# A change to a kernel

A Trainium2 kernel in raw Bass. Each change is traced through the code before it is run; then its result is given, and at the end why.

## The inputs

From the reference program:

~~~python
D_MODEL = 1024
BATCH = 1
SEQ = 512
DEPTH = 1
MIX_WIDTH = D_MODEL
DA_HEADS = 4
DA_QK_DIM = 64
DA_V_DIM = 2 * DA_QK_DIM
DA_WIDTH = DA_HEADS * DA_V_DIM
RET_HEADS = 4
RET_QK_DIM = 64
RET_V_DIM = 2 * RET_QK_DIM
RET_WIDTH = RET_HEADS * RET_V_DIM
Q_BLOCK = 128
RET_CHUNK = 128
EPS = 1e-6
DA_Q_COLS = DA_HEADS * 2 * DA_QK_DIM
DA_K_COLS = DA_HEADS * 2 * DA_QK_DIM
DA_V_COLS = DA_WIDTH
DA_G_COLS = DA_WIDTH
RET_Q_COLS = RET_HEADS * RET_QK_DIM
RET_K_COLS = RET_HEADS * RET_QK_DIM
RET_V_COLS = RET_WIDTH
RET_G_COLS = RET_WIDTH
IN_WIDTH = DA_Q_COLS + DA_K_COLS + DA_V_COLS + DA_G_COLS + RET_Q_COLS + RET_K_COLS + RET_V_COLS + RET_G_COLS
CONV_WIDTH = D_MODEL
CONV_K = 3
N_Q_HEADS = 16
N_KV_HEADS = 4
HEAD_DIM = 64
ATTN_WIDTH = N_Q_HEADS * HEAD_DIM
KV_WIDTH = N_KV_HEADS * HEAD_DIM
WINDOW = 128
BLOCK = 128
N_BRANCHES = 2
NEG_INF = -1e30
IN_COLS = sum(IN_SIZES)
SPLIT_POINTS = tuple(int(c) for c in np.cumsum(IN_SIZES)[:-1])
_drawn_inputs = setup_inputs
def setup_inputs(seed=0):
    out = dict(first_inputs(seed))
    for name, value in second_inputs(seed + 1).items():
        if name != "x":
            out[name + "_2"] = value
    return out
def setup_inputs(seed=0):
    import zlib
    import numpy as np
    out = dict(_drawn_inputs(seed))
    spreads = {}
    factors = {'norm_w': 3.102,
     'q_norm_w': 8.0,
     'k_norm_w': 8.0,
     'lambda_q1': 64.0,
     'lambda_q2': 3.71,
     'lambda_k2': 5.695,
     'subln_w': 8.0,
     'q_norm_g_2': 39.417,
     'k_norm_g_2': 33.595,
     'sinks_2': 64.0,
     'gate_b_2': 64.0,
     'norm_g_2': 3.589}
    for name, (base, spread) in spreads.items():
        noise = np.random.default_rng([zlib.crc32(name.encode()), seed]).standard_normal(out[name].shape)
        drawn = base * np.exp(spread * noise) if base else spread * noise
        out[name] = __import__('jax').numpy.asarray(drawn.astype(out[name].dtype))
    for name, factor in factors.items():
        out[name] = (out[name] * factor).astype(out[name].dtype)
    return out
~~~

## The kernel

This version passes the check below. Parts that the changes do not touch are left out, as marked.

~~~python
from contextlib import ExitStack
import concourse.bass as bass
from concourse import mybir
F32 = mybir.dt.float32
F32R = mybir.dt.float32r
I32 = mybir.dt.int32
ALU = mybir.AluOpType
ACT = mybir.ActivationFunctionType
AXX = mybir.AxisListType.X
P = 128
S = 512
ST = S // P
D = 1024
KC = D // P
EPS = 1e-6
# ... lines 16 to 18 left out
DA_HEADS = 4
# ... lines 20 to 92 left out
            (NAT, [("w_out", 0)]), (NAT, [("w_out", 512)]),
            (NAT, [("w_in_2", K2)]), (NAT, [("w_in_2", Q2)]), (NAT, [("w_in_2", Q2 + 512)]),
            (TRA, [("w_in_2", Z2 + P * j) for j in range(4)]),
            (TRA, [("w_in_2", Z2 + 512 + P * j) for j in range(4)])][u]
    if u < U_COUT:
        t = u - U_CONV
        return TRA, [("w_in_2", c + P * t) for c in (CV, CC, CB, CZ)]
    return TRA, [("w_conv_out_2", P * (4 * (u - U_COUT) + j)) for j in range(4)]
UNIT = [unit_columns(u) for u in range(UNITS)]
NATURAL_BEFORE = [sum(UNIT[v][0] == NAT for v in range(u)) for u in range(UNITS)]
# ... lines 103 to 110 stand in the diff
SO_HI_AT = ((AOUT - 1, 0), (AOUT - 1, 1), (AOUT, 0), (AOUT, 1))
SO_LOW_AT = ((AOUT, 0), (AOUT, 1), (AOUT + 1, 1), (AOUT + 2, 1))
XS_HOOKS = (7, 7, 8, 9)
XD_HOOKS = (10, 11, 12, 13, 14, 15, 16, 18)
TURNS = [("KT", U_Q, 0, 3), ("QT", U_V, 0, 4), ("KT2", U_Q20, 0, 3), ("QT2", U_Q21, 0, 3), ("QT2", U_Z0, 4, 4)]
def steps_after(n, half):
    out = []
    i = 2 * n + half
    if i == 0:
        out.append(("XT", 2))
# ... lines 121 to 141 left out
    for kind, unit, first, later in TURNS:
        j = 2 * (n - 4 * unit) + half - later
        if 0 <= j < 4:
            out.append((kind, first + j))
    i = 2 * (n - 4 * U_KV) + half
    out += [("XS", s) for s in range(ST) if XS_HOOKS[s] == i]
    if i in XD_HOOKS:
        out.append(("XD", XD_HOOKS.index(i)))
    if (n, half) == (4 * U_RQK + 1, 0):
        out.append(("DECAYS", 0))
# ... lines 152 to 157 stand in the diff
        out.append(("TW", g - 2))
    if 0 <= g < DA_STEPS:
        out.append(("S", g))
    if 1 <= g < DA_STEPS + 1:
        out.append(("W", g - 1))
    if 3 <= g < DA_STEPS + 3 and g % ST == (ST - 1 + 3) % ST:
        out.append(("AN", (g - 3) // ST))
# ... lines 165 to 173 stand in the diff
            out += [("KV", h), ("RS", h)]
        if 1 <= h < RET_HEADS + 1:
            out.append(("RA", h - 1))
    finals = {21: 0, 22: 1, 23: 2, 25: 3, 27: 4, 29: 5, 32: 6, 34: 7}
    if g in finals:
        out.append(("F", finals[g]))
    if g - 1 in finals:
        out.append(("FL", finals[g - 1]))
    if g in RET_NORMS:
        out.append(("RB", RET_NORMS.index(g)))
# ... lines 184 to 219 left out
def build(nc, a):
    with ExitStack() as ctx:
        def sb(name, shape, dt=F32, stack=ctx):
            return stack.enter_context(nc.sbuf_tensor(name, shape, dt))
        def sem(name):
            return ctx.enter_context(nc.semaphore(name))
# ... lines 226 to 250 left out
        rs_v = sb("rs_v", [P, 32]); rs_y = sb("rs_y", [P, 32]); rs_t = sb("rs_t", [P, 32])
# ... lines 252 to 263 left out
        one = ExitStack()
        scoring = ExitStack()
        q_stack = sb("q_stack", [P, 2 * DA_HEADS, S], F32R, stack=scoring)
        scoring.close()
        rk_own = sb("rk_own", [P, RET_HEADS, S], stack=one)
        q_decT = sb("q_decT", [P, RET_HEADS, S], stack=one)
# ... lines 270 to 272 left out
        va = sb("va", [P, ST, 512], stack=one)
        rqk = sb("rqk", [P, ST, 512], stack=one)
        prob = sb("prob", [P, 2, 2, S], stack=one)
# ... lines 276 to 278 left out
        rqT = sb("rqT", [P, 2, S], stack=one)
        sq = sb("sq", [P, S], stack=one)
        th = sb("th", [P, S], stack=one)
        rs_row_1 = sb("rs_row_1", [P, S], stack=one)
        o_raw = sb("o_raw", [P, 4, ST, P], stack=one)
        vr = sb("vr", [P, ST, 512], stack=one)
        gT = sb("gT", [P, KC, S], stack=one)
        mix_hi = sb("mix_hi", [P, KC, S], F32R, stack=one)
        mix_lo = sb("mix_lo", [P, KC, S], F32R, stack=one)
        k_hi2, k_lo2 = mix_hi, mix_lo
        table = sb("table", [P, 2, TAB], stack=one)
        diff = sb("diff", [P, TAB], stack=one)
        k_decay = sb("k_decay", [P, ST, RET_HEADS, 2, HD], stack=one)
        dmat = sb("dmat", [P, RET_HEADS, P], stack=one)
        decays = sb("decays", [P, 2, RET_HEADS, P], stack=one)
        lam_s = sb("lam_s", [P, 2], stack=one); lam_e = sb("lam_e", [P, 2], stack=one); neg_lam = sb("neg_lam", [P, 1], stack=one)
        first_use = sb("first_use", [P, 1], stack=one)
        lam_j = sb("lam_j", [P, HD], stack=one)
# ... lines 297 to 302 stand in the diff
        rec = sb("rec", [P, 8, 2], stack=one); lam_rec = sb("lam_rec", [P, 2, 1], stack=one)
        one.close()
        stage = prob[:].rearrange("p a b s -> p (a b) s")
        two = ExitStack()
        x1 = sb("x1", [P, ST, D], stack=two)
        gating = ExitStack()
        gT2 = sb("gT2", [P, KC, S], stack=gating)
        gating.close()
        part = sb("part", [P, KC, S], stack=two)
        convolved = ExitStack()
# ... lines 313 to 434 left out
        def halves(c):
            return (slice(0, HD), slice(HD, P))[::1 - 2 * c]
# ... lines 437 to 442 left out
        score = ctx.enter_context(nc.psum_tensor("score", [P, 2, S], F32))
# ... lines 444 to 469 left out
        dec_abs = sem("dec_abs"); dec_exp = sem("dec_exp")
        lam_sum = sem("lam_sum"); lam_exp = sem("lam_exp")
        weights_ready = sem("weights_ready")
        sq_done = sem("sq_done"); sq_used = sem("sq_used")
        heads_done = sem("heads_done")
        qk_hi_done = sem("qk_hi_done")
        qk2_hi_done = sem("qk2_hi_done")
        t_done = sem("t_done"); t_free = sem("t_free")
        scores_done = sem("scores_done"); score_read = sem("score_read")
        neg_max = sem("neg_max"); exp_done = sem("exp_done"); weight_done = sem("weight_done")
# ... lines 480 to 486 stand in the diff
        th_done = sem("th_done"); mix_hi_done = sem("mix_hi_done"); mixed = sem("mixed")
        scores2 = sem("scores2"); score2_copied = sem("score2_copied"); score2_read = sem("score2_read"); neg_max2 = sem("neg_max2")
        exp2_done = sem("exp2_done"); weight2_done = sem("weight2_done")
        rec2_done = sem("rec2_done")
        v2_hi_done = sem("v2_hi_done"); pT_done = sem("pT_done"); pT_hi_done = sem("pT_hi_done"); pT_split = sem("pT_split")
        av2_done = sem("av2_done")
        o2_low = sem("o2_low")
        o2_summed = sem("o2_summed")
        o2_gated = sem("o2_gated")
        o2_split = sem("o2_split"); yc_done = sem("yc_done"); merged = sem("merged")
        cv_zero = sem("cv_zero")
        act_chain = sem("act_chain"); dve_chain = sem("dve_chain"); pool_chain = sem("pool_chain")
# ... lines 499 to 537 left out
        def _(sp):
# ... lines 539 to 559 left out
            for i in range(1, 4):
                cols_i = slice(256 * i, 256 * i + 256)
# ... lines 562 to 579 left out
            def load_x_again(i):
                if i == 0:
                    sp.wait_ge(av_done, DA_STEPS + RET_HEADS)
                h, pair = divmod(i, 2)
                tiles, columns = slice(2 * pair, 2 * pair + 2), slice(512 * h, 512 * h + 512)
                sp.dma_start(x1[:, tiles, columns],
                             a["x"][0, 256 * pair:256 * pair + 256, columns].rearrange("(t p) d -> p t d", p=P)).then_inc(x_again[h], 16)
# ... lines 587 to 604 left out
                    sp.dma_start(a["out"][0, t * P:(t + 1) * P, col * 512:(col + 1) * 512],
                                 x1[:, t, col * 512:(col + 1) * 512]).then_inc(out_written, 16)
            sp.wait_ge(out_written, 16 * 2 * ST)
        @block.gpsimd
        def _(pool):
            pool.memset(ident[:], 0.0).then_inc(pool_chain, 1)
            pool.wait_ge(pool_chain, 1)
            pool.affine_select(out=ident[:], in_=ident[:], compare_op=ALU.not_equal, fill=1.0, base=0,
                               pattern=[[-1, P]], channel_multiplier=1).then_inc(setup, 1)
            pool.iota(table[:, 0, :].bitcast(I32), pattern=[[1, TAB]], base=-CENTRE, channel_multiplier=-1).then_inc(setup, 1)
# ... lines 615 to 624 stand in the diff
                raw, hi, _ = ring(n)
# ... lines 626 to 631 stand in the diff
                    blocks = blocks[:1]
                pool.wait_ge(pT_hi_done, m + 1)
                if m:
                    pool.wait_ge(av2_done, m)
                for c, (op, base, pattern, step) in enumerate(blocks):
                    pool.affine_select(out=pT_hi[:, c, :, :], in_=pT[:, 0, :, :], compare_op=op, fill=0.0,
                                       base=base, pattern=pattern, channel_multiplier=step)
                pool.wait_ge(pT_done, m + 1)
                for c, (op, base, pattern, step) in enumerate(blocks):
                    last = pool.affine_select(out=pT_lo[:, c, :, :], in_=pT[:, 1, :, :], compare_op=op, fill=0.0,
# ... lines 642 to 673 left out
            pool.wait_ge(raw_landed[0], 16)
            pool.tensor_scalar(w_hi[:, 0, 512:D], w_raw[:, 0, 512:D], 1.0, 1.0, ALU.mult, ALU.mult).then_inc(hi_done, 1)
            for n in range(1, SLOTS - 1):
                round_piece(n)
            for n in range(GATES):
                for half in range(2):
                    if half == 1:
                        for m in ROUNDED_AT.get(n, ()):
                            if not AOUT <= m < COUT:
                                round_piece(m)
# ... lines 684 to 689 stand in the diff
                    if SO_SUM_AT[i] == n:
                        attended_sum(i)
                if n in SUM_AT:
                    gather(SUM_AT.index(n))
            for m in ROUNDED_AT[GATES]:
                round_piece(m)
            for n in LOW_BY_DMA:
                gather_low(n)
        @block.scalar
        def _(act):
# ... lines 700 to 702 left out
            def done(ins):
                chain[0] += 1
                ins.then_inc(act_chain, 1)
                act.wait_ge(act_chain, chain[0])
            def take_xt(m):
# ... lines 708 to 711 left out
                act.activation(x_raw[b][0][:, c, :], xt_banks[c % 4], ACT.Copy, scale=norm_cols[:, m:m + 1]).then_inc(xt_hi_done, 1)
# ... lines 713 to 718 left out
            act.activation(first_use[:], ident[:, 0:1], ACT.Copy)
# ... lines 720 to 728 left out
            def distance_table(h):
                act.activation(table[:, h % 2, :], diff[:], ACT.Abs, scale=2.0 ** (-8.0 * (h + 1) / DA_HEADS)).then_inc(distance_done, 1)
            def round_out(n):
                raw, hi, _ = ring(n)
                act.wait_ge(raw_landed[slot_of(n)], 16 * landings(n))
                wait_room(act, n)
                act.activation(hi, raw, ACT.Copy).then_inc(out_hi_done, 1)
            def round_block(n):
                raw, hi, _ = ring(n)
                act.wait_ge(raw_landed[slot_of(n)], 16 * landings(n))
                wait_room(act, n)
                act.activation(hi, raw, ACT.Copy).then_inc(block_hi_done, 1)
                if n in LOW_BY_DMA:
                    act.wait_ge(block_hi_done, n - ROUNDED_BY_ACT + 1)
                    act.activation(ring(n)[2], hi.bitcast(F32), ACT.Copy, scale=-1.0).then_inc(minus_done, 1)
            def take_first(c):
# ... lines 745 to 748 left out
                act.activation(u_sum, gate_banks[7 * c % 8], ACT.Copy).then_inc(u_copied, 1)
            def take_first_out(pair):
# ... lines 751 to 754 left out
                act.activation(u_sum, out_bank(7 * pair), ACT.Copy).then_inc(out_first, 1)
            def take_tanh(c, r):
                act.wait_ge(combined, 7 * c + COMBINED[(S4, A22)[r]])
                for h in range(2):
                    for g in range(2):
                        t = KC * g + c + 4 * h
                        x = logit[:, r, h, g, :]
                        last = act.activation(x, x, ACT.Tanh, bias=half_b[:, t:t + 1], scale=0.5 - h)
                last.then_inc(logits_done, 1)
            def round_merged(c, r):
                act.wait_ge(gated, 6 * c + 3 * r + 3)
                act.activation(pair_of(m_hi, c, r)[:, r:2, :], pair_of(part, c, r)[:, r:2, :], ACT.Copy).then_inc(m_hi_done, 1)
            def gate_step(x):
# ... lines 768 to 784 left out
                if PRODUCTS + 1 <= x < PRODUCTS + 3:
                    for k in (2 * (x - PRODUCTS - 1), 2 * (x - PRODUCTS - 1) + 1):
                        act.wait_ge(s_summed, k + 1)
                        for t in (k, k + 4):
                            act.activation(s_hi[:, t, :], part[:, t, :], ACT.Copy).then_inc(s_hi_done, 1)
            last_tanh = ()
            def take_low(m):
# ... lines 792 to 794 left out
                for odd in range(2):
                    act.activation(o2_sum[odd * HD:(odd + 1) * HD, :, :], o2_heads(slice(HD, P), odd), ACT.Copy).then_inc(o2_low, 1)
            def take_retention(m):
                act.wait_ge(rt_done, m + 1)
                if m == 0:
                    act.wait_ge(halves_set, 4)
                if m == 2:
                    act.wait_ge(av_done, DA_STEPS)
                if m < 2:
                    for c in range(2):
                        last = act.activation(rk_own[:, 2 * m + c, :], score[:, m % 2, :], ACT.Copy, scale=half_of[:, c:c + 1])
                else:
                    last = act.activation(rqT[:, m - 2, :], score[:, m % 2, :], ACT.Copy)
                last.then_inc(rt_free, 1)
            for n in range(PIECES):
                for half in range(2):
                    for kind, m in STEPS[(n, half)]:
                        if kind == "RT":
                            take_retention(m)
                    for u, j in tiles_done(n, half):
# ... lines 815 to 818 left out
                        if u in (U_K, U_Q):
# ... lines 820 to 824 left out
                            act.activation(stage[:, j, :], b, ACT.Copy, scale=rs_x[:, 0, j:j + 1]).then_inc(evacuated[j], 1)
                        elif u == U_V:
                            act.wait_ge(t_done, T_USE[("KT", 3)] + 1)
                            act.activation(va[:, j, :], b, ACT.Copy, scale=rs_x[:, 0, j:j + 1]).then_inc(evacuated[j], 1)
                        elif u == U_RQK:
                            act.wait_ge(t_done, T_USE[("KT", 3)] + 1)
                            act.activation(rqk[:, j, 0:256], b[:, 0:256], ACT.Copy, scale=rs_x[:, 0, j:j + 1])
                            act.activation(rqk[:, j, 256:512], b[:, 256:512], ACT.Copy, scale=rs_k[:, j:j + 1]).then_inc(evacuated[j], 1)
                        elif u == U_RV:
                            act.activation(vr[:, j, :], b, ACT.Copy, scale=rs_x[:, 0, j:j + 1]).then_inc(evacuated[j], 1)
                        elif u in (U_GA, U_GR):
# ... lines 836 to 839 left out
                            act.activation(th[:], gT[:, g, :], ACT.Tanh, scale=0.5).then_inc(th_done, 1)
                        elif u in (U_O0, U_O1):
# ... lines 842 to 845 left out
                            act.activation(sq[:], x1[:, j, h * 512:(h + 1) * 512], ACT.Square,
                                           accum_out=ssq_half[:, j, h:h + 1]).then_inc(ssq_done, 1)
                        elif u == U_KV:
                            act.wait_ge(rs_done, 2)
                            done(act.activation(stage2[:, j, 0:256], b[:, 0:256], ACT.Copy, scale=rs_x[:, 1, j:j + 1]))
                            act.activation(v2[:, j, :, 0, :],
                                                b[:, 256:512].rearrange("p (h d) -> p h d", h=KV_HEADS),
                                                ACT.Copy, scale=rs_x[:, 1, j:j + 1]).then_inc(v2_hi_done, 1)
                            square(sq2[:, 0:256], stage2[:, j, 0:256])
                        elif u in (U_Q20, U_Q21):
# ... lines 856 to 858 left out
                            act.activation(held[:, j, :], b, ACT.Copy, scale=rs_x[:, 1, j:j + 1]).then_inc(evacuated[j], 1)
                            wait_evacuated(act, u, j)
                            square(sq2[:], held[:, j, :])
                        elif U_CONV <= u < U_COUT and j == 0:
                            if u > U_CONV:
                                wait_evacuated(act, u - 1, 1)
                            act.activation(vt[:], b, ACT.Copy).then_inc(evacuated[0], 1)
                        else:
                            if u >= U_COUT:
                                t = 4 * (u - U_COUT) + j
                                act.wait_ge(out_combined, OUT_PIECES)
                                act.activation(part[:, t, :], b, ACT.Copy, scale=0.5).then_inc(evacuated[j], 1)
# ... lines 871 to 876 left out
                            act.activation(th2[:], b, ACT.Tanh, scale=0.5).then_inc(th_done, 1)
                    if n == FINAL + 2 * A11 + 1:
                        wait_block(act, A11, half)
                        act.wait_ge(combined, 7 * PAIRS)
                        act.activation((th2, acc)[half][:], block_banks[0][half], ACT.Copy).then_inc(p1_copied, 1)
                    if n >= GATES and half == 1:
                        gate_step(n - GATES)
                    if (n, half) in SO_HI_AT:
                        product, after_sums = ((S2, 3), (S1, 1), (S4, 4), (S3, 2))[SO_HI_AT.index((n, half))]
                        act.wait_ge(so_summed, after_sums)
                        act.activation(sum_of_attended(product)[0], raw_sum(product), ACT.Copy).then_inc(so_hi_done, 1)
# ... lines 888 to 892 left out
                    if half == 1 and COUT + 2 <= n < COUT + 6:
                        q = n - COUT - 2
                        act.wait_ge(sx_summed, (4, 6, 8, 10)[q])
                        act.activation(quarter(sx_hi, *SX_AT[q]), quarter(sx, *SX_AT[q]), ACT.Copy).then_inc(sx_hi_done, 1)
                    if (n, half) in ((4 * U_K + 3, 1), (4 * U_Q + 3, 1)):
                        for j in range(ST):
                            wait_evacuated(act, n // 4, j)
                            square((sq, th)[j % 2][:], stage[:, j, :], 2)
                    for kind, m in STEPS[(n, half)]:
# ... lines 902 to 906 left out
                        elif kind == "RS_ROW":
                            act.wait_ge(rs_turned, m + 1)
                            act.activation(rs_row_1[:], bank_o[:], ACT.Copy).then_inc(rs_row_done, 1)
                        elif kind == "XS":
                            act.wait_ge(rs_done, 2)
                            act.activation(xs[:, :, m * P:(m + 1) * P], x1[:, m, :].rearrange("p (k d) -> p k d", k=KC),
                                           ACT.Copy, scale=rs_x[:, 1, m:m + 1]).then_inc(xs_done, 1)
                        elif kind == "XD":
                            act.wait_ge(xd_done, m + 1)
                            act.activation(xt_hi[:, m, :], xd_banks[m % 3], ACT.Copy, scale=norm_cols[:, KC + m:KC + m + 1]).then_inc(xd_hi_done, 1)
                        elif kind == "PARAMS":
                            act.wait_ge(dec_abs, 1)
                            act.activation(dec_e[:], dec_a[:], ACT.Exp, scale=-1.0).then_inc(dec_exp, 1)
                            act.wait_ge(lam_sum, 1)
                            act.activation(lam_e[:], lam_s[:], ACT.Exp).then_inc(lam_exp, 1)
                        elif kind == "KT":
# ... lines 923 to 925 left out
                            for mp in range(2):
                                here, there = halves(mp)
                                for r in (here, there):
                                    last = act.activation(k_hi2[r, 2 * m + mp, :], turn_banks[m % 2][here, :], ACT.Copy, scale=kw[here, :])
                                last.then_inc(qk_hi_done, 1)
                        elif kind == "QT":
                            act.wait_ge(t_done, T_USE[(kind, m)] + 1)
                            for mp in range(2):
                                here, _ = halves(mp)
                                act.activation(q_stack[here, 2 * m + mp, :], bank_t[here, :], ACT.Copy, scale=qws[here, :]).then_inc(qk_hi_done, 1)
                        elif kind == "TW":
# ... lines 937 to 939 left out
                            act.activation(wT[:, m % 2, :], bank_t[:], ACT.Copy).then_inc(t_free, 1)
                        elif kind == "S":
# ... lines 942 to 946 left out
                            if m % ST == 0 and ST <= m < DA_STEPS - ST:
                                distance_table(m // ST + 1)
                        elif kind == "RA" or kind == "AV" and m % ST == ST - 1:
                            h = m // ST if kind == "AV" else DA_HEADS + m
                            act.wait_ge(av_done, m + 1 if kind == "AV" else DA_STEPS + m + 1)
                            if h >= 4:
                                act.wait_ge(t_done, T_USE[("F", h - 4)] + 1)
                            o = o_raw[:, h % 4, :, :].rearrange("p i v -> p (i v)")
                            if kind == "AV":
                                for i in range(ST):
                                    last = act.activation(o_raw[:, h, i, :], bank_o[:, i * P:(i + 1) * P], ACT.Copy,
                                                          scale=rec[:, (m - m % ST + i) % 8, 0:1])
                                last.then_inc(o_free, 1)
                            else:
# ... lines 961 to 966 stand in the diff
                        elif kind == "KT2":
                            act.wait_ge(t_done, T_USE[(kind, m)] + 1)
                            act.activation(k2_hi[:, m, :], bank_t[:], ACT.Copy, scale=k2w).then_inc(qk2_hi_done, 1)
                        elif kind == "QT2":
                            act.wait_ge(t_done, T_USE[(kind, m)] + 1)
                            for c in range(2):
                                here, _ = halves(c)
                                act.activation(q2(2 * m + c)[here, :, :], bank_t[here, :].rearrange("p (s q) -> p s q", s=ST),
                                               ACT.Copy, scale=q2ws[here, :]).then_inc(qk2_hi_done, 1)
                        elif kind == "S2":
                            if m >= KV_HEADS:
                                act.wait_ge(scores2, m + 1)
                                act.wait_ge(t_done, T_USE[("TP", m - 2)] + 1)
                                act.activation(own_scores(prob2[:, m % 2, :, 0:P]), two_keys(1), ACT.Copy).then_inc(score2_copied, 1)
# ... lines 981 to 987 left out
                        elif kind == "W2":
                            act.wait_ge(rec2_done, m + 1)
                            for r in range(GROUP):
                                last = act.activation(prob2[:, m % 2, r, 0:P], prob2[:, m % 2, r, 0:P], ACT.Copy, scale=rec2[:, m % 4, r:r + 1])
# ... lines 992 to 994 left out
                        elif kind == "OS":
                            act.wait_ge(o2_gated, WIN_STEPS)
                            tokens = slice(0, 256 if m < 4 else S)
                            act.activation(o2_hi[:, m, tokens], gT2[:, m, tokens], ACT.Copy).then_inc(o2_hi_done, 1)
                        elif kind == "TP":
# ... lines 1000 to 1002 left out
                            act.activation(pT[:, 0, :, :], bank_t[:].rearrange("p (r x) -> p r x", r=GROUP), ACT.Copy).then_inc(pT_hi_done, 1)
# ... lines 1004 to 1009 left out
                        act.wait_ge(decay_arg, 1)
                        act.activation(ret_c[:], ret_c[:], ACT.Exp).then_inc(decay_done, 1)
                    if (n, half) == (4 * U_RQK + 2 + RET_HEADS, 0):
                        act.wait_ge(decay_arg, 1 + RET_HEADS)
                        act.activation(dmat[:], dmat[:], ACT.Exp).then_inc(decay_done, 1)
                        act.activation(decays[:], decays[:], ACT.Exp).then_inc(decay_done, 1)
        @block.vector
        def _(dve):
            chain = [0]
            def done(ins):
# ... lines 1020 to 1034 stand in the diff
                dve.scalar_tensor_tensor(out=x_raw[b][1][:, c, :], in0=xt_banks[c % 4], scalar=norm_cols[:, m:m + 1],
                                         in1=x_raw[b][0][:, c, :].bitcast(F32), op0=ALU.mult, op1=ALU.subtract).then_inc(xt_split, 1)
            def split_piece(n):
                if AOUT <= n < COUT:
                    dve.wait_ge(out_hi_done, n - AOUT + 1)
                elif n < ROUNDED_BY_ACT:
                    dve.wait_ge(hi_done, n + 1 - (OUT_PIECES if n >= COUT else 0))
                else:
                    dve.wait_ge(block_hi_done, n - ROUNDED_BY_ACT + 1)
                raw, hi, lo = ring(n)
                dve.tensor_tensor(lo, raw, hi.bitcast(F32), ALU.subtract).then_inc(w_split, 1)
            dve.memset(sq[:], 0.0).then_inc(warm_ready, 1)
# ... lines 1047 to 1089 left out
            def prepare_decays():
                dve.wait_ge(diff_done, 1)
                minus_p = diff[:, CENTRE:CENTRE + 1]
                for c in range(2):
                    here, there = halves(c)
                    dve.memset(half_of[here, c:c + 1], 1.0).then_inc(halves_set, 1)
                    dve.memset(half_of[there, c:c + 1], 0.0).then_inc(halves_set, 1)
# ... lines 1097 to 1114 left out
            def head_sums(dst, buf, heads):
                sums[0] += 1
                dve.wait_ge(sq_done, sums[0])
                dve.tensor_reduce(dst, buf.rearrange("p (h d) -> p h d", h=heads), AXX, ALU.add).then_inc(sq_used, 1)
# ... lines 1119 to 1122 left out
            def take_tiles(n, half):
                for u, j in tiles_done(n, half):
                    b = bank(u, j)
                    if u in (U_K, U_Q, U_KV, U_Q20, U_Q21):
                        heads = 4 if u == U_KV else 8
                        st, buf = (stage, sq) if u < U_KV else (stage3 if u == U_Q21 else stage2, sq2)
# ... lines 1129 to 1133 left out
                        for i in {0: (), 1: (), 2: (0, 1, 2), 3: (3,)}[j] if u in (U_K, U_Q) else (j,):
                            src = th if u in (U_K, U_Q) and i % 2 else buf
                            head_sums(rs_v[:, heads * i:heads * i + heads], src[:, 0:heads * HD], heads)
                        if j == 3:
                            dve.wait_ge(sq_used, sums[0])
                            rsqrt(4 * heads, HD)
                            for s in range(ST):
                                y = rs_y[:, heads * s:heads * s + heads]
                                src = st[:, s, 0:heads * HD].rearrange("p (h d) -> p h d", h=heads)
                                if u == U_K:
                                    dve.tensor_tensor(k_heads[:, s, :].rearrange("p (h d) -> p h d", h=heads), src,
                                                      y.unsqueeze(2).broadcast_to([P, heads, HD]), ALU.mult).then_inc(heads_done, 1)
                                elif u == U_KV:
                                    dst = k_dup[:, s, :]
                                    dve.tensor_tensor(
                                        dst.rearrange("p (h c d) -> p h c d", h=heads, c=2),
                                        src.unsqueeze(2).broadcast_to([P, heads, 2, HD]),
                                        y.unsqueeze(2).unsqueeze(3).broadcast_to([P, heads, 2, HD]), ALU.mult).then_inc(heads_done, 1)
                                else:
                                    dve.tensor_tensor(src, src, y.unsqueeze(2).broadcast_to([P, heads, HD]),
# ... lines 1154 to 1229 left out
            def input_sums(q):
                x = [[[quarter(t, row, col).bitcast(F32) for t in (xt_hi, xt_lo)] for col in range(2)] for row in range(2)]
                s1, s2, s4, s3 = (quarter(sx, *at) for at in SX_AT)
                def add(out, one, other, op):
                    dve.tensor_tensor(out, one, other, op).then_inc(sx_summed, 1)
                    sx_count[0] += 1
                    dve.wait_ge(sx_summed, sx_count[0])
                def minus(out, one, other):
                    dve.scalar_tensor_tensor(out=out, in0=one, scalar=-1.0, in1=other, op0=ALU.mult, op1=ALU.subtract).then_inc(sx_summed, 1)
# ... lines 1239 to 1300 left out
            def gate_step(x):
                c, i = divmod(x, 7)
                ended = c - 1 if 0 < c <= PAIRS else None
                if i == 0 and ended is not None:
# ... lines 1305 to 1307 left out
                if i == 1 and ended is not None:
                    merged_low(ended, 1)
                if i == 2 and ended is not None:
# ... lines 1311 to 1332 left out
            def add_blocks(product, s):
# ... lines 1334 to 1339 left out
                def add(i, out, one, other, op=ALU.add):
                    if added(product, s, i) > 1:
                        dve.wait_ge(x_added, added(product, s, i) - 1)
                    dve.tensor_tensor(out, one, other, op).then_inc(x_added, 1)
# ... lines 1344 to 1363 left out
            def take_steps(n, half):
                for kind, m in STEPS[(n, half)]:
                    if kind == "XT":
                        take_xt_low(m)
                    elif kind == "RS_X":
                        dve.wait_ge(ssq_done, ST + 2 * ST * m)
                        if m == 0:
                            done(dve.tensor_copy(rs_v[:, 0:ST], ssq[:]))
                        else:
                            done(dve.tensor_tensor(rs_v[:, 0:ST], ssq_half[:, :, 0], ssq_half[:, :, 1], ALU.add))
                        rsqrt(ST, D)
                        if m == 0:
                            dve.tensor_scalar(rs_k[:], rs_y[:, 0:ST], QK_SCALE, None, ALU.mult)
                        dve.tensor_copy(rs_x[:, m, :], rs_y[:, 0:ST]).then_inc(rs_done, 1)
                        if m == 0:
                            dve.memset(ones, 1.0)
                            dve.tensor_tensor(diag.rearrange("p (s r) -> p s r", s=ST), ident[:].unsqueeze(1).broadcast_to([P, ST, P]),
                                              rs_y[:, 0:ST].unsqueeze(2).broadcast_to([P, ST, P]), ALU.mult).then_inc(diag_done, 1)
# ... lines 1382 to 1392 left out
                    elif kind in ("KT", "QT"):
                        for mp in range(2):
                            here, there = halves(mp)
                            dve.wait_ge(qk_hi_done, 2 * T_USE[(kind, m)] + mp + 1)
                            dst, high, scale = (k_lo2, k_hi2, kw) if kind == "KT" else (q_stack, q_stack, qws)
                            b = turn_banks[m % 2 if kind == "KT" else 0]
                            for r in ((here, there) if kind == "KT" else (there,)):
                                low = dve.scalar_tensor_tensor(out=dst[r, 2 * m + mp, :], in0=b[here, :], scalar=scale[here, :],
# ... lines 1401 to 1443 left out
                        dve.scalar_tensor_tensor(out=prob[:, sl, 0, :], in0=prob[:, sl, 1, :], scalar=lam_rec[:, sl, 0:1],
                                                 in1=prob[:, sl, 0, :], op0=ALU.mult, op1=ALU.add).then_inc(weight_done, 1)
                    elif kind == "RN":
                        dve.wait_ge(decay_done, 1)
                        if m == 0:
                            for j in range(ST):
                                wait_evacuated(dve, U_RQK, j)
                        dve.tensor_tensor(k_decay[:, :, :, m, :], rqk[:, :, 256:512].rearrange("p s (h d) -> p s h d", h=RET_HEADS),
                                          ret_c[:, m, :].unsqueeze(1).unsqueeze(3).broadcast_to([P, ST, RET_HEADS, HD]),
                                          ALU.mult).then_inc(ret_scaled, 1)
# ... lines 1454 to 1460 stand in the diff
                                last = dve.tensor_tensor(q_decT[d * HD:(d + 1) * HD, h, :].rearrange("p (s q) -> p s q", s=ST),
                                                         score[here, m % 2, :].rearrange("p (s q) -> p s q", s=ST),
                                                         decays[here, d, h, :].unsqueeze(1).broadcast_to([HD, ST, P]), ALU.mult)
                        last.then_inc(q_decayed, 1)
                    elif kind == "KV":
                        kv, state = ([t[:, c * P:(c + 1) * P] for c in range(ST)] for t in (score[:, 0, :], prob[:, m % 2, 1, :]))
                        f, b = slice(0, HD), slice(HD, P)
                        dve.wait_ge(kr_done, 2 * m + 1)
                        if m < 2:
                            dve.wait_ge(weight_done, DA_STEPS)
                        else:
                            dve.wait_ge(av_done, DA_STEPS + m - 1)
# ... lines 1473 to 1484 left out
                    elif kind == "RS":
                        dve.wait_ge(kr_done, 2 * m + 2)
                        if m == 0:
                            dve.wait_ge(decay_done, 2)
                        if m < 2:
                            dve.wait_ge(t_done, T_USE[("TW", DA_STEPS - 1)] + 1)
                        dve.tensor_tensor(prob[:, m % 2, 0, :].rearrange("p (c q) -> p c q", c=ST), score[:, 1, :].rearrange("p (c q) -> p c q", c=ST),
                                          dmat[:, m, :].unsqueeze(1).broadcast_to([P, ST, P]), ALU.mult).then_inc(kr_free, 1)
                    elif kind == "AN":
                        h = m
# ... lines 1495 to 1512 stand in the diff
                        dve.scalar_tensor_tensor(out=gT[:, m, :], in0=bank_t[:], scalar=sub_s[:, 0:1] if m < DA_HEADS else 0.5,
                                                 in1=gT[:, m, :], op0=ALU.mult, op1=ALU.mult).then_inc(t_free, 1)
                    elif kind == "FL":
                        dve.wait_ge(mix_hi_done, m + 1)
                        dve.tensor_tensor(mix_lo[:, m, :], gT[:, m, :], mix_hi[:, m, :].bitcast(F32), ALU.subtract).then_inc(mixed, 1)
                    elif kind == "S2":
                        i, j = divmod(m, KV_HEADS)
                        if m == 0:
                            dve.wait_ge(setup_mask, 1)
                        dve.wait_ge(scores2, m + 1)
# ... lines 1523 to 1531 left out
                        else:
                            dve.wait_ge(score2_copied, m - KV_HEADS + 1)
                            for b in range(2):
                                last = dve.copy_predicated(prob2[:, m % 2, b::2, 0:P],
                                                           mask[:, P:2 * P].bitcast(I32).unsqueeze(1).broadcast_to([P, 2, P]),
# ... lines 1537 to 1554 left out
                    elif kind == "AG":
# ... lines 1556 to 1558 left out
                        for odd in range(2):
                            r = slice(odd * HD, (odd + 1) * HD)
                            dve.wait_ge(o2_low, 2 * m + odd + 1)
                            dve.tensor_tensor(o2_sum[r, :, :], o2_heads(slice(0, HD), odd), o2_sum[r, :, :], ALU.add).then_inc(o2_summed, 1)
# ... lines 1563 to 1565 left out
                    elif kind == "OS":
                        dve.wait_ge(o2_gated, WIN_STEPS)
                        dve.wait_ge(o2_hi_done, m + 1)
                        tokens = slice(0, 256 if m < 4 else S)
# ... lines 1570 to 1615 left out
        def _(pe):
# ... lines 1617 to 1638 left out
            def step(kind, m):
# ... lines 1640 to 1703 left out
                elif kind == "RT":
                    if m < 2:
                        pe.wait_ge(score_read, 2 * DA_STEPS)
                    else:
                        pe.wait_ge(rt_free, m - 1)
                    if m == 0:
                        for j in range(ST):
                            wait_evacuated(pe, U_RQK, j)
                    for s in range(ST):
                        if m < 2:
                            src = rqk[:, s, 256 + m * P:256 + (m + 1) * P]
                        else:
                            src = rqk[:, s, (m - 2) * P:(m - 1) * P]
                        last = pe.transpose(score[:, m % 2, s * P:(s + 1) * P], src, ident[:])
                    last.then_inc(rt_done, 1)
# ... lines 1719 to 1725 stand in the diff
                    else:
                        pe.wait_ge(kr_free, 2 * m - 1)
                    for c in range(ST):
                        last = pe.matmul(score[:, 0, c * P:(c + 1) * P], k_decay[:, c, m, :, :].rearrange("p c d -> p (c d)"),
                                         vr[:, c, m * P:(m + 1) * P], start=True, stop=True)
                    last.then_inc(kr_done, 1)
# ... lines 1732 to 1737 stand in the diff
                    last.then_inc(kr_done, 1)
                elif kind == "RA":
                    pe.wait_ge(kr_free, 2 * m + 2)
                    pe.wait_ge(o_free, DA_HEADS + m)
                    for c in range(ST):
                        tile = slice(c * P, (c + 1) * P)
                        pe.matmul(bank_o[:, tile], prob[:, m % 2, 0, tile], vr[:, c, m * P:(m + 1) * P], start=True, stop=False)
                        last = pe.matmul(bank_o[:, tile], q_decT[:, m, tile], prob[:, m % 2, 1, tile], start=False, stop=True)
                    last.then_inc(av_done, 1)
                elif kind == "F":
                    pe.wait_ge(o_normed, m + 1)
                    transposes((kind, m), [o_raw[:, m % 4, i, :] for i in range(ST)], quarters(bank_t))
# ... lines 1750 to 1756 left out
                elif kind == "S2":
                    i, j = divmod(m, KV_HEADS)
                    keys = slice(max(i - 1, 0) * P, (i + 1) * P)
                    width = P if i == 0 else 2 * P
# ... lines 1761 to 1764 left out
                    for r in range(GROUP):
                        dst = score[:, r % 2, (r // 2) * 256:(r // 2) * 256 + width]
# ... lines 1767 to 1772 left out
                elif kind == "AV2":
                    i, j = divmod(m, KV_HEADS)
                    pe.wait_ge(pT_split, m + 1)
                    if m == 0:
                        for s in range(ST):
                            wait_evacuated(pe, U_KV, s)
                        pe.wait_ge(o_free, DA_HEADS + RET_HEADS)
# ... lines 1780 to 1787 left out
            def keep_busy(count):
                for _ in range(count):
                    pe.matmul(bank(U_K, 3)[:, 0:256], sq[:, 0:P], sq[:, 0:256], start=True, stop=True)
# ... lines 1791 to 1966 left out
~~~

## The check

Each version is built for the chip and then run in the instruction-level simulator with its race detector on. The run must end, and the outputs must be finite and agree with the reference within bounds. A version can fail by a data race, a semaphore race, a deadlock, NaN or inf, wrong values, a read of memory that it has not written, or a refusal by the build. The simulator fills memory that was never written with NaN and refuses most reads of bytes that still belong to an earlier tile.

## Change 1, to the kernel above

~~~diff
--- before.py
+++ after.py
@@ -103,8 +103,8 @@
 DA_STEPS = DA_HEADS * ST
 WIN_STEPS = ST * KV_HEADS
 DA_FIRST = 4 * U_RQK
-RET_FIRST = DA_STEPS + 4
-RET_NORMS = (RET_FIRST + 3, RET_FIRST + 5, RET_FIRST + 9, RET_FIRST + 11)
+RET_FIRST = DA_STEPS + 5
+RET_NORMS = (RET_FIRST + 3, RET_FIRST + 5, RET_FIRST + 7, RET_FIRST + 9)
 WIN_FIRST = 4 * U_Z0 + 5
 X_AGAIN_AT = range(4 * U_O0 + 3, 4 * U_O0 + 7)
 SO_SUM_AT = (AOUT - 4, AOUT - 3, AOUT - 3, AOUT - 2)
@@ -152,6 +152,9 @@
     if half == 0 and 4 * U_RQK + 2 <= n < 4 * U_RQK + 2 + RET_HEADS:
         out.append(("DMAT", n - 4 * U_RQK - 2))
     g = 2 * (n - DA_FIRST) + half
+    x = 2 * (g - DA_STEPS - 1)
+    if 0 <= x < 4:
+        out += [("RT", x), ("RT", x + 1)]
     if 3 <= g < DA_STEPS + 3:
         out.append(("AV", g - 3))
     if 2 <= g < DA_STEPS + 2:
@@ -165,9 +168,6 @@
     out += [("ON", h) for h in range(DA_HEADS) if g == DA_STEPS + 3 + h // 2]
     if g in (10, 11):
         out.append(("RN", g - 10))
-    x = 2 * (g - DA_STEPS - 1)
-    if 0 <= x < 4:
-        out += [("RT", x), ("RT", x + 1)]
     h, odd = divmod(g - RET_FIRST, 2)
     if not odd:
         if 0 <= h < RET_HEADS:
@@ -297,6 +297,7 @@
         dec = sb("dec", [P, 8], stack=one); dec_a = sb("dec_a", [P, 8], stack=one); dec_e = sb("dec_e", [P, 8], stack=one)
         dec_z = sb("dec_z", [P, 8], stack=one); dec_q = sb("dec_q", [P, 8], stack=one); dec_p = sb("dec_p", [P, 8], stack=one)
         log_g = sb("log_g", [P, 8], stack=one); steps_to = sb("steps_to", [P, 2], stack=one); half_of = sb("half_of", [P, 2], stack=one)
+        rs_o = sb("rs_o", [P, 2 * DA_STEPS], stack=one); ret_mean = sb("ret_mean", [P, DA_STEPS], stack=one); minus_half = sb("minus_half", [P, ST], stack=one)
         ret_c = sb("ret_c", [P, 4, RET_HEADS], stack=one); rs_k = sb("rs_k", [P, ST], stack=one)
         neg_log_b = sb("neg_log_b", [P, 4], stack=one)
         mx = sb("mx", [P, 2, 2], stack=one); neg_mx = sb("neg_mx", [P, 2, 2], stack=one); den = sb("den", [P, 2, 2], stack=one)
@@ -480,7 +481,7 @@
         av_done = sem("av_done"); o_free = sem("o_free"); o_normed = sem("o_normed")
         diff_done = sem("diff_done"); distance_done = sem("distance_done")
         decay_arg = sem("decay_arg"); decay_done = sem("decay_done")
-        ret_scaled = sem("ret_scaled"); q_decayed = sem("q_decayed"); halves_set = sem("halves_set")
+        ret_scaled = sem("ret_scaled"); q_decayed = sem("q_decayed"); o_root = sem("o_root"); o_mean = sem("o_mean"); halves_set = sem("halves_set")
         rt_done = sem("rt_done"); rt_free = sem("rt_free")
         kr_done = sem("kr_done"); kr_free = sem("kr_free")
         gates_done = sem("gates_done")
@@ -615,10 +616,10 @@
             def prepare_mask():
                 pool.wait_ge(piece_done, 4 * U_KV)
                 pool.memset(mask[:], 0.0).then_inc(pool_chain, 1)
-                pool.wait_ge(pool_chain, 2)
+                pool.wait_ge(pool_chain, 3)
                 pool.affine_select(out=mask[:], in_=mask[:], compare_op=ALU.is_ge, fill=BIG, base=P,
                                    pattern=[[-1, 2 * P]], channel_multiplier=1).then_inc(pool_chain, 1)
-                pool.wait_ge(pool_chain, 3)
+                pool.wait_ge(pool_chain, 4)
                 pool.affine_select(out=mask[:], in_=mask[:], compare_op=ALU.is_ge, fill=BIG, base=-1,
                                    pattern=[[1, 2 * P]], channel_multiplier=-1).then_inc(setup_mask, 1)
             def round_piece(n):
@@ -626,6 +627,13 @@
                 pool.wait_ge(raw_landed[slot_of(n)], 16 * landings(n))
                 wait_room(pool, n)
                 pool.tensor_scalar(hi, raw, 1.0, 1.0, ALU.mult, ALU.mult).then_inc(hi_done, 1)
+            def retention_root(m):
+                columns = slice(ST * m, ST * m + ST)
+                if m == 0:
+                    pool.memset(minus_half[:], -0.5).then_inc(pool_chain, 1)
+                    pool.wait_ge(pool_chain, 2)
+                pool.wait_ge(o_mean, m + 1)
+                pool.tensor_tensor(rs_o[:, DA_STEPS + ST * m:DA_STEPS + ST * m + ST], ret_mean[:, columns], minus_half[:], ALU.pow).then_inc(o_root, 1)
             def part_keys(m):
                 blocks = [(ALU.is_ge, 0, [[0, GROUP], [1, P]], -1), (ALU.is_ge, -1, [[0, GROUP], [-1, P]], 1)]
                 if m < KV_HEADS:
@@ -684,6 +692,8 @@
                     for kind, m in STEPS[(n, half)]:
                         if kind == "TP":
                             part_keys(m)
+                        elif kind == "RB":
+                            retention_root(m)
                 if n == 4 * U_Q20:
                     prepare_mask()
                 for i in range(4):
@@ -961,6 +971,13 @@
                                 act.activation(o, bank_o[:], ACT.Copy).then_inc(o_free, 1)
                             act.wait_ge(o_free, h + 1)
                             square(sq[:], o)
+                        elif kind in ("ON", "RB"):
+                            h = m if kind == "ON" else DA_HEADS + m
+                            act.wait_ge(o_root, 1 if kind == "ON" else m + 2)
+                            for i in range(ST):
+                                o = o_raw[:, h % 4, i, :]
+                                last = act.activation(o, o, ACT.Copy, scale=rs_o[:, ST * h + i:ST * h + i + 1])
+                            last.then_inc(o_normed, 1)
                         elif kind == "F":
                             act.wait_ge(t_free, T_USE[(kind, m)] + 1)
                             act.activation(mix_hi[:, m, :], gT[:, m, :], ACT.Copy).then_inc(mix_hi_done, 1)
@@ -1020,15 +1037,18 @@
                 chain[0] += 1
                 ins.then_inc(dve_chain, 1)
                 dve.wait_ge(dve_chain, chain[0])
-            def rsqrt(n, width):
+            def rsqrt(n, width, out=None, ready=None):
                 v, y, t = rs_v[:, 0:n], rs_y[:, 0:n], rs_t[:, 0:n]
                 done(dve.tensor_scalar(v, v, 1.0 / width, EPS, ALU.mult, ALU.add))
                 done(dve.tensor_scalar(t.bitcast(I32), v.bitcast(I32), 1, None, ALU.logical_shift_right))
                 done(dve.tensor_scalar(y.bitcast(I32), t.bitcast(I32), -1.0, float(RSQRT_SEED), ALU.mult, ALU.add))
-                for _ in range(3):
+                for i in range(3):
                     done(dve.scalar_tensor_tensor(out=t, in0=y, scalar=-0.5, in1=y, op0=ALU.mult, op1=ALU.mult))
                     done(dve.tensor_tensor(t, t, v, ALU.mult))
-                    done(dve.scalar_tensor_tensor(out=y, in0=t, scalar=1.5, in1=y, op0=ALU.add, op1=ALU.mult))
+                    if i == 2 and ready is not None:
+                        dve.scalar_tensor_tensor(out=out, in0=t, scalar=1.5, in1=y, op0=ALU.add, op1=ALU.mult).then_inc(ready, 1)
+                    else:
+                        done(dve.scalar_tensor_tensor(out=y, in0=t, scalar=1.5, in1=y, op0=ALU.add, op1=ALU.mult))
             def take_xt_low(m):
                 b, c = divmod(m, KC)
                 dve.wait_ge(xt_hi_done, m + 1)
@@ -1454,7 +1474,7 @@
                     elif kind == "RT" and m >= 2:
                         if m == 2:
                             dve.wait_ge(decay_done, 3)
-                        dve.wait_ge(rt_done, m + 1)
+                        dve.wait_ge(rt_free, m + 1)
                         for c in range(2):
                             here, h = slice(c * HD, (c + 1) * HD), 2 * (m - 2) + c
                             for d in range(2):
@@ -1495,18 +1515,12 @@
                         head_sums(rs_v[:, ST * h:ST * h + ST], sq[:], ST)
                         if h == DA_HEADS - 1:
                             dve.wait_ge(sq_used, sums[0])
-                            rsqrt(DA_STEPS, P)
-                    elif kind == "ON":
-                        o = o_raw[:, m, :, :]
-                        dve.tensor_tensor(o, o, rs_y[:, ST * m:ST * m + ST].unsqueeze(2).broadcast_to([P, ST, P]), ALU.mult).then_inc(o_normed, 1)
+                            rsqrt(DA_STEPS, P, rs_o[:, 0:DA_STEPS], o_root)
                     elif kind == "RB":
-                        h = m
-                        head_sums(rs_v[:, 0:ST], sq[:], ST)
+                        mean = ret_mean[:, ST * m:ST * m + ST]
+                        head_sums(mean, sq[:], ST)
                         dve.wait_ge(sq_used, sums[0])
-                        dve.wait_ge(o_normed, DA_HEADS + h)
-                        rsqrt(ST, P)
-                        o = o_raw[:, h, :, :]
-                        dve.tensor_tensor(o, o, rs_y[:, 0:ST].unsqueeze(2).broadcast_to([P, ST, P]), ALU.mult).then_inc(o_normed, 1)
+                        dve.tensor_scalar(mean, mean, 1.0 / P, EPS, ALU.mult, ALU.add).then_inc(o_mean, 1)
                     elif kind == "F":
                         dve.wait_ge(t_done, T_USE[(kind, m)] + 1)
                         dve.wait_ge(gates_done, m + 1)
@@ -1719,7 +1733,7 @@
                 elif kind == "KV":
                     if m == 0:
                         pe.wait_ge(rt_free, 4)
-                        pe.wait_ge(q_decayed, 2)
+                        pe.wait_ge(q_decayed, 1)
                         pe.wait_ge(ret_scaled, 2)
                         for j in range(ST):
                             wait_evacuated(pe, U_RV, j)
@@ -1732,6 +1746,8 @@
                 elif kind == "RS":
                     if m:
                         pe.wait_ge(kr_free, 2 * m)
+                    else:
+                        pe.wait_ge(q_decayed, 2)
                     for c in range(ST):
                         last = pe.matmul(score[:, 1, c * P:(c + 1) * P], rk_own[:, m, c * P:(c + 1) * P],
                                          rqT[:, m // 2, c * P:(c + 1) * P], start=True, stop=True)
~~~

### Trace

1. Hunks in order.
- Constants: `RET_FIRST` goes from 20 to 21, and `RET_NORMS` from 23, 25, 29, 31 to 24, 26, 28, 30.
- `steps_after`: the `RT` entries (g = 17 gives RT0, RT1; g = 18 gives RT2, RT3) move ahead of `AV`, `TW`, `AN`, `ON`.
- SBUF: `rs_o` [P,32], `ret_mean` [P,16], `minus_half` [P,4], 208 bytes per partition in stack `one`.
- Semaphores `o_root` and `o_mean` are added.
- GpSimd: mask waits on `pool_chain` become 3 and 4; `retention_root` is new and is called at `RB`.
- ScalarE: a new `ON`/`RB` branch scales `o_raw` in place.
- VectorE: `rsqrt` gains `out`/`ready`; `RT` waits on `rt_free`; `ON` goes; `RB` now only makes a mean.
- TensorE: KV0 waits `q_decayed` 1; RS0 waits 2.

2. `pool_chain` by hand. The ident memset gives 1. `retention_root(0)` does `pool.memset(minus_half[:], -0.5).then_inc(pool_chain, 1)`, giving 2, and waits 2. In `prepare_mask` the memset gives 3, waited as 3; the first affine_select gives 4, waited as 4.
Does RB0 come before the mask on this queue? RB0 is at g = 24, so n = 4*U_RQK + 12. The mask is at n == 4*U_Q20. The unit list places output units and KV2 between the gates and Q2, and RQK is before the retention value unit and the gate units. Even without the exact constants, more than three units lie between RQK and Q20. The counts hold on the printed lines; other users of `pool_chain` in omitted lines cannot be seen.

3. `o_root` has increments from two engines. Could Pool's increment satisfy ScalarE's wait for 1? VectorE posts the first at AN3 (g = 18). Pool's first needs `o_mean` 1, posted after `head_sums` waits `sq_done` for RA0's square. ScalarE issues that square at g = 23, after its own `act.wait_ge(o_root, 1 ...)` at g = 19. So Pool's increment is ordered after VectorE's. Then RB m waits m+2: 2, 3, 4, 5, each from Pool in turn. No ambiguity arises.

4. Who writes `rs_o` before each read? `rsqrt(DA_STEPS, P, rs_o[:, 0:DA_STEPS], o_root)` fills columns 0 to 15, shape [P,16] matching `y` and `t`. ON h reads 4h+i, at most 15. Pool writes 16+4m to 19+4m; RB with h = 4+m reads 4h+i, the same four. For m = 3 that is 28 to 31 of 32. Every column is written under a semaphore before its read.

5. The final Newton step no longer waits through `done`. Can a later instruction overwrite `rs_t` or `rs_y` while it reads? The next `rsqrt` comes with RS_X 1, after the output projection. Before that VectorE waits on `sq_done` for RA0 at RB0, which follows ScalarE's wait on `o_root` 1, hence the step's completion. The removed `ON`/`RB` were the other readers of that `rs_y`, so none of them reads a stale value. This also retires the dropped `dve.wait_ge(o_normed, DA_HEADS + h)`, which had protected `rs_y`.

6. RB mean. `head_sums(mean, sq[:], ST)` writes `ret_mean`, then `dve.wait_ge(sq_used, sums[0])` precedes the in-place tensor_scalar, whose completion posts `o_mean`. The Trainium skill's VectorE page says its DRAIN does not make a same-engine read-after-write safe; this wait covers that. Pool waits `o_mean` m+1. `minus_half` was waited for at m = 0, so later trips read finished bytes. All operands are fp32 SBUF, so GpSimd touches no PSUM. On the legality of pow there, the Trainium skill does not say.

7. `o_raw` in place on ScalarE. The square of head h reads it after `act.wait_ge(o_free, h + 1)`; ON waits `o_root`, which follows `sq_done` of every head, so that read is finished. RB m likewise follows RA m's square through `o_mean`. `o_normed` counts 1 to 8 in order on one FIFO engine. F at g = 21, 22, 23, 25 uses 1 to 4 (ON at 19, 20); F4 to F7 at 27, 29, 32, 34 use RB at 24, 26, 28, 30. RA m at g = 23, 25, 27, 29 refills slot m after F m at 21, 22, 23, 25. All are earlier in the queues.

8. RT moved forward: can g = 18 lock? ScalarE begins the half with `take_retention(2)`, which waits `av_done` 16. TensorE now issues RT2, RT3, then AV15. RT2 waits `rt_free` 1 and RT3 waits 2, both posted from g = 17. AV15 is therefore reachable; its weights were turned by TW15 at g = 17. VectorE's RT2 waits `rt_free` 3, which needs AV15 done; AN3 behind it needed AV15 as well. No cycle appears.
At g = 17, RT0 needs `score_read` 32, from S steps ending at g = 15.

9. Score banks. VectorE's read of `score[here, m % 2, :]` now follows ScalarE's copy of the same bank through `rt_free` m+1, which removes an overlap of the kind the Trainium skill's PSUM page counts as a collision. KV0 writes bank 0: `rt_free` 4 covers ScalarE, `q_decayed` 1 covers VectorE's RT2. RT3's bank 1 is not touched until RS0, which waits `q_decayed` 2. RA0 reads `q_decT` after `kr_free` 2, posted after RS0. The split wait is exact.

10. Could Pool, held at RB, starve the rest? RB falls at even g, hence half 0 of n, before `ROUNDED_AT[n]` at half 1. VectorE's RB m needs RA m's square from the half before, and pieces up to n-1. A cycle would need VectorE to split, ahead of its steps in half 0, a piece rounded at n; that placement is in omitted lines. `round_piece` runs up to `SLOTS - 2` before the loop, so rounding leads use, and nothing printed closes a cycle.

11. Aliasing. Stack `two` reuses `one`. The last reads of `rs_o`, `ret_mean` and `minus_half` lead through `o_normed` 8 to F7, `mix_hi` and the output projection. What overlays them is not printed; later phase-two writes would stand behind that chain. The three tensors are 208 bytes; the total cannot be formed.

12. Weighing. No fault was found on the printed lines. The riskiest new access is ScalarE's read of Pool-made `rs_o`, closed by `act.wait_ge(o_root, 1 if kind == "ON" else m + 2)`. Residual risks are pow on GpSimd and Pool's queue position. A pass is forecast; a build refusal or deadlock would be next.

Verdict before the run: it passes the check (chance of passing: 82 in 100).

### Result

The version passed the check. It also gave the right result on a Trainium2 chip.

## Why change 1 passed

A near version failed with a data race:

~~~text
PsumBankConflict: PSUM bank conflict (core 0): Activation READ(score) and the earlier DVE READ(score) both use PSUM bank 4, partitions 0-31, and nothing orders them: the earlier instruction is DVE instruction #310 and engine Activation is only synchronized with DVE instructions through #307.
Prior Instruction I-2753 : DVE TensorTensor out=[dt.float32@q_decT_set+131072:[[2048, 64], [1, 512]]] in=[dt.float32@score_set:[[1024, 64], [1, 512]], dt.float32@decays_set+512:[[1024, 64], [0, 4], [1, 128]]] op=AluOpType.mult 
[cut]
~~~

From that version to this one:

~~~diff
--- before.py
+++ after.py
@@ -105,5 +105,5 @@
 DA_FIRST = 4 * U_RQK
 RET_FIRST = DA_STEPS + 5
-RET_NORMS = (RET_FIRST + 3, RET_FIRST + 5, RET_FIRST + 9, RET_FIRST + 11)
+RET_NORMS = (RET_FIRST + 3, RET_FIRST + 5, RET_FIRST + 7, RET_FIRST + 9)
 WIN_FIRST = 4 * U_Z0 + 5
 X_AGAIN_AT = range(4 * U_O0 + 3, 4 * U_O0 + 7)
@@ -1475,5 +1475,5 @@
                         if m == 2:
                             dve.wait_ge(decay_done, 3)
-                        dve.wait_ge(rt_done, m + 1)
+                        dve.wait_ge(rt_free, m + 1)
                         for c in range(2):
                             here, h = slice(c * HD, (c + 1) * HD), 2 * (m - 2) + c
~~~

The weakest place is the second read of each `score` bank holding turned retention queries. For RT2 and RT3, ScalarE copies `score[:, m % 2, :]` into `rqT` and VectorE multiplies the same bank by `decays` into `q_decT`.

Before the change both engines waited only on `rt_done` m+1 for the bank itself, yet no collision was possible. VectorE met RT after AN3, whose `head_sums` waits on `sq_done`. ScalarE issues that square after `take_retention(2)` and `take_retention(3)`, which open the half.

Moving RT ahead of AN in `steps_after` removed that order. The near version kept `dve.wait_ge(rt_done, m + 1)`, and the checker named an Activation READ and a DVE READ of `score` in bank 4. The DVE operands fix the trip: `q_decT_set+131072` is partitions 64 to 127 of head 0, and `decays_set+512` is d = 1, so m = 2. The Activation is likely the `rqT` copy of that trip.

`dve.wait_ge(rt_free, m + 1)` waits for that copy. The deciding rule, in the message and on the Trainium skill's PSUM page, is that two engines may not use one bank and quadrant unordered, two reads included.

Toward TensorE, `q_decayed` 1 before KV0 and 2 before RS0 cover VectorE's reads. The chip run was right as well.

The trace in hindsight. The forecast was right. Step 9 decided it, through `rt_free` m+1, although step 12 ranked the `rs_o` read as the riskier access.

Step 9 is false in "which removes an overlap": the earlier kernel had none, because AN3's `sq_done` wait ordered VectorE's RT after ScalarE's copies. The change's own reordering opened the gap that the new wait closes.

Steps 2, 5 and 10 rested partly on left-out lines: the place of U_RQK among the units, of RS_X 1, and of VectorE's piece splitting. The passing run settles the doubts about pow on GpSimd and a Pool deadlock for this build; the chip's right result bears on pow there too.

To carry over. When a step is moved earlier in an engine's list, look for waits in the steps it passes that ordered it against another engine. For PSUM, count two reads of one bank and quadrant as a pair that needs such an order.
